# Attention weights times values for 96 heads of 1024 rows

A Trainium2 kernel in Tile, and a series of changes to it. Each change is traced through the code, then its result is given.

The 96 heads are handled four at a time as 24 quads, and each quad as two units of 16 row groups, so there are 48 units. Pool loads the attention weights and most of `v` as bf16; PE transposes the weights as pairs of bf16 in fp32 words, spreads `v` with a 0/1 matrix, multiplies, and transposes the product back. DVE and ACT share the copies out of PSUM into `at`, `vbf` and `ot`, and ACT copies the finished rows, except half of the last unit's, which DVE copies, into the ten-slot ring `osb`, whose slots 4 and 5 hold the first fp32 `v` pair at the start. Pool and SP store the quads from `osb`. Apart from the first `v` load and the closing lines on ACT, everything runs in one critical section, where hand-written semaphores with running counts order the engines.

## The reference

~~~python
import numpy as np
def setup_inputs():
    batch, n_heads, seq, head_dim = 8, 12, 1024, 64
    return {
        "attn_weights": np.random.randn(batch, n_heads, seq, seq).astype(np.float32),
        "v": np.random.randn(batch, n_heads, seq, head_dim).astype(np.float32),
    }
def reference(attn_weights: np.ndarray, v: np.ndarray) -> np.ndarray:
    return np.einsum('bhqs,bhsd->bhqd', attn_weights, v).astype(np.float32)
import numpy as _np_drawn
_drawn = setup_inputs
def setup_inputs():
    _np_drawn.random.seed(5946337)
    return _drawn()
~~~

## The kernel

This version passes the check below.

~~~python
from contextlib import ExitStack
import concourse.bass as bass
import concourse.tile as tile
from concourse import bass_utils, mybir
from concourse.bass import ds, ts
from concourse._compat import with_exitstack
@with_exitstack
def kernel_body(
    ctx: ExitStack,
    tc: tile.TileContext,
    attn_weights: bass.AP,
    v: bass.AP,
    out: bass.AP,
):
    nc = tc.nc
    fp32 = mybir.dt.float32
    bf16 = mybir.dt.bfloat16
    PE, DVE, ACT = (getattr(mybir.EngineType, x) for x in ("PE", "DVE", "Activation"))
    B, H, Q, S = attn_weights.shape
    D = v.shape[-1]
    NH = B * H
    P = 128
    VH = 4
    VP = P // VH
    G = Q // VP // 2
    GH = G // 2
    HP = P // 2
    KW = S // (2 * P)
    SB = S // P
    VB = S // VP // SB
    NV = NH // VH
    NU = 2 * NV
    HELD_FROM = NV - 8
    BY_SYNC = NV - 4
    NO = 8 + 2
    V_SLOT = 4
    HALVED = NU - 2
    TOGETHER = 8
    BURSTS = {8: ((0, 8),), 16: ((8, 2), (10, 6))}
    def slot(q):
        return q % NO
    attn_q = attn_weights.rearrange("b (hq four) (p r) s -> (b hq) (four p) (r s)", four=VH, p=VP)
    out_q = out.rearrange("b (hq four) (p r) d -> (b hq) (four p) (r d)", four=VH, p=VP)
    out_h = out.rearrange("b h q d -> (b h) q d")
    def out_n(q, fours):
        return out_h[ds(q * VH, fours * VH)].rearrange(
            "(n four) (p r) d -> (four p) n (r d)", four=VH, p=VP
        )
    v_2 = v.rearrange("b h q d -> (b h) q d").rearrange(
        "(hq two four) (p r) d -> hq (four p) two (r d)", two=2, four=VH, p=VP
    )
    def on_dve(g):
        return g % 8 in (0, 2, 4, 5, 7)
    def count_of(g):
        return sum(on_dve(x) == on_dve(g) for x in range(g + 1))
    PER_DVE = sum(on_dve(g) for g in range(G))
    PER_ACT = G - PER_DVE
    sem = tc.alloc_semaphore
    sb = lambda name, shape, dt: nc.alloc_sbuf_tensor(name, shape, dt).ap()
    ident = sb("ident", [P, P], fp32)
    spread = sb("spread", [P, VB, P], bf16)
    abf = [sb(f"abf{i}", [P, G, S], bf16) for i in range(2)]
    at = sb("at", [P, G, KW, P, 2], bf16)
    vr = sb("vr", [P, 2, VB, SB * D], bf16)
    vbf = sb("vbf", [P, SB, VH, D], bf16)
    ot = sb("ot", [P, GH, P], fp32)
    osb = sb("osb", [P, NO, 2 * G, D], fp32)
    v32 = osb[:, ds(V_SLOT, 2)].rearrange("p n r d -> p n (r d)")
    bank = [nc.alloc_psum_tensor(f"bank{i}", [P, 512], fp32).ap() for i in range(8)]
    pt = [b.rearrange("p (k j) -> p k j", k=KW) for b in bank[:4]]
    po = bank[4:6]
    px = bank[6:8]
    s_abf = [sem(f"s_abf{i}") for i in range(2)]
    s_second = {n: sem(f"s_second{n}") for n in range(HALVED, NU)}
    s_v0, s_v = sem("s_v0"), sem("s_v")
    s_osb = sem("s_osb")
    s_held, s_end = sem("s_held"), sem("s_end")
    s_t = {True: sem("s_t_dve"), False: sem("s_t_act")}
    s_sp = [sem("s_sp_dve"), sem("s_sp_act")]
    s_m = [sem("s_m_dve"), sem("s_m_act")]
    s_back = sem("s_back")
    s_cp = [sem(f"s_cp{g}") for g in range(G - 4)]
    s_last = [sem("s_last_dve"), sem("s_last_act")]
    s_ot = [sem(f"s_ot{h}") for h in range(2)]
    s_vbf = [sem(f"s_vbf{h}") for h in range(2)]
    s_out, s_fin = sem("s_out"), [sem("s_fin0"), sem("s_fin1")]
    s_memset, s_const, s_vr = sem("s_memset"), sem("s_const"), sem("s_vr")
    s_half, s_free = sem("s_half"), sem("s_free")
    nc.sync.dma_start(out=v32[:, 0], in_=v_2[0][:, 0])
    with tc.tile_critical(sync_engine=mybir.EngineType.Pool, no_gpsimd_drain=True):
        pe = nc.tensor
        def transpose_g(a, g, n):
            if g >= 4:
                pe.wait_ge(s_cp[g - 4], n)
            words = a[:, g].bitcast(fp32).rearrange("p (c k) -> p k c", k=KW)
            for k in range(KW):
                last = pe.matmul(
                    out=pt[g % 4][:, k],
                    lhsT=words[:, k],
                    rhs=ident,
                    is_transpose=True,
                    start=(k == 0),
                    stop=(k == KW - 1),
                )
            last.then_inc(s_t[on_dve(g)])
        def spread_v(two, banks):
            for h, ps in enumerate(banks):
                rows = ds(h * VP, VP)
                for b in range(VB):
                    last = pe.matmul(
                        out=ps,
                        lhsT=spread[rows, b],
                        rhs=vr[rows, two, b],
                        start=(b == 0),
                        stop=(b == VB - 1),
                    )
                last.then_inc(s_sp[h % 2])
        def transpose_back(parts=((0, 4, px[0]), (4, 4, px[1]))):
            for j0, jn, ps in parts:
                for j in range(jn):
                    last = pe.matmul(
                        out=ps[:, ds(j * P, P)],
                        lhsT=ot[:, j0 + j],
                        rhs=ident,
                        is_transpose=True,
                        start=(j == 0),
                        stop=(j == jn - 1),
                    )
                last.then_inc(s_back)
        def multiply(outs, h, half):
            n = 0
            for kw in range(KW):
                for par in range(2):
                    last = pe.matmul(
                        out=outs,
                        lhsT=vbf[:, 2 * kw + par, h],
                        rhs=at[:, ds(half * GH, GH), kw, ds(h * VP, VP), par],
                        start=(n == 0),
                        stop=(n == SB - 1),
                    )
                    n += 1
            return last
        def wait_both(s, n):
            for x in s:
                pe.wait_ge(x, n)
        def pe_unit(i, n, loaded, it):
            pe.wait_ge(*loaded)
            for g in range(G):
                if g == GH:
                    pe.wait_ge(s_half, n)
                transpose_g(abf[i], g, n)
            wait_both(s_ot, n)
            if i == 0:
                pe.wait_ge(s_vr, it)
                odd = pe.snap((it - 1) % 2)
                with pe.If(odd > 0):
                    spread_v(1, po + px)
                with pe.Else():
                    spread_v(0, po + px)
                wait_both(s_vbf, it * 2)
            transpose_back()
            wait_both(s_last, n)
            for hp in range(2):
                for h in range(2):
                    for half in range(2):
                        outs = po[hp][ds(half * D, D), ds(h * GH * VP, GH * VP)]
                        last = multiply(outs, 2 * hp + h, half)
                last.then_inc(s_m[hp])
        pe.wait_ge(s_const, 1 + VH)
        with nc.Fori(1, NV + 1, 1, engines=(PE,)) as it:
            loaded = pe.snap(it * 16)
            second = pe.snap(it * 2)
            first = pe.snap(second - 1)
            pe_unit(0, first, (s_abf[0], loaded), it)
            pe_unit(1, second, (s_abf[1], loaded), it)
        wait_both(s_ot, NU + 1)
        transpose_back()
        def engine(dve):
            eng = nc.vector if dve else nc.scalar
            copy = nc.vector.tensor_copy if dve else nc.scalar.copy
            per = PER_DVE if dve else PER_ACT
            e = 0 if dve else 1
            def spread_copy(h, ps, count):
                eng.wait_ge(s_sp[e], count)
                copy(
                    out=vbf[:, :, h], in_=ps.rearrange("p (k d) -> p k d", k=SB)
                ).then_inc(s_vbf[e])
            def back_copy(rows, j0, jn, ps, count):
                eng.wait_ge(s_back, count)
                return copy(
                    out=rows.rearrange("p (half j) d -> p j half d", half=2)[:, ds(j0, jn)],
                    in_=ps[:, ds(0, jn * P)].rearrange("p (j half d) -> p j half d", half=2, d=D),
                )
            def rows_of(n):
                return osb[:, slot(n // 2), ds(n % 2 * G, G)]
            def back_copies(rows, count, free=None):
                if free is not None:
                    eng.wait_ge(s_free, free)
                for k in range(2):
                    last = back_copy(rows, 4 * k, 4, px[k], count + k + 1)
                last.then_inc(s_out)
            def copy_g(g, count):
                eng.wait_ge(s_t[dve], count)
                ins = copy(
                    out=at[:, g].rearrange("c k j two -> c (k j two)"),
                    in_=bank[g % 4].bitcast(bf16),
                )
                if g < G - 4:
                    ins.then_inc(s_cp[g])
                elif g == (G - 1 if dve else G - 2):
                    ins.then_inc(s_last[e])
            def product(count):
                eng.wait_ge(s_m[e], count)
                copy(
                    out=ot.rearrange("c j (h p) -> c h j p", h=VH)[:, ds(2 * e, 2)],
                    in_=po[e].rearrange("c (h j p) -> c h j p", h=2, j=GH),
                ).then_inc(s_ot[e])
            mine = [g for g in range(G) if on_dve(g) == dve]
            def unit(n, base, rows, free):
                of_t, of_sp, of_back, of_m = base
                for g in mine:
                    copy_g(g, of_t + (n * per + count_of(g)))
                if n % 2 == 0:
                    spread_copy(e, po[e], of_sp + (n + 1))
                    spread_copy(2 + e, px[e], of_sp + (n + 2))
                if not dve:
                    back_copies(rows, of_back + 2 * n, free)
                product(of_m + (n + 1))
            un = 4
            with nc.Fori(1, NU // un + 1, 1, engines=(DVE if dve else ACT,)) as it:
                base = [eng.snap(it * (un * k) - un * k) for k in (per, 1, 2, 1)]
                if dve:
                    for n in range(un):
                        unit(n, base, None, None)
                else:
                    first = eng.snap((it * 2 - 2) % NO)
                    second = eng.snap((it * 2 - 1) % NO)
                    before = eng.snap((it * 2 + (NO - 3)) % NO)
                    free = eng.snap(it + 0)
                    for n, q in enumerate((before, first, first, second)):
                        rows = osb[:, ds(q, 1), ds((n - 1) % 2 * G, G)].rearrange(
                            "p one r d -> p (one r) d"
                        )
                        unit(n, base, rows, free if n == 1 else None)
            k = 1 - e
            back_copy(rows_of(NU - 1), 4 * k, 4, px[k], 2 * NU + k + 1).then_inc(s_fin[k])
        nc.vector.memset(ident, 0.0).then_inc(s_memset)
        nc.vector.memset(spread, 0.0).then_inc(s_memset)
        for h in range(2):
            nc.vector.memset(ot[:, :, ds(h * HP, HP)], 0.0).then_inc(s_ot[h])
        for half in range(2):
            last = nc.vector.tensor_copy(
                out=vr[:, 0, ds(half * (VB // 2), VB // 2)].rearrange("p b x -> p (b x)"),
                in_=v32[:, 0, ds(half * (SB * D * VB // 2), SB * D * VB // 2)],
            )
        last.then_inc(s_vr)
        engine(True)
        engine(False)
        nc.scalar.wait_ge(s_held, 16 * (BY_SYNC - HELD_FROM) // 2)
        pool = nc.gpsimd
        def load_attn(n):
            pieces = [(0, G)] if n < HALVED else [(0, GH), (GH, GH)]
            for g0, gn in pieces:
                pool.dma_start(
                    out=abf[n % 2][:, ds(g0, gn)].rearrange("p g s -> p (g s)"),
                    in_=attn_q[n // 2][:, ds((n % 2 * G + g0) * S, gn * S)],
                ).then_inc(s_abf[n % 2] if g0 == 0 else s_second[n], 16)
        def load_v(iv):
            pool.dma_start(
                out=vr.rearrange("p two b x -> p two (b x)"), in_=v_2[iv]
            ).then_inc(s_v, 16)
        def store(q, fours, eng, done):
            eng.wait_ge(s_out, 2 * (q + fours) + 1)
            at_slot = osb[:, ds(slot(q), fours)].rearrange("p n r d -> p n (r d)")
            eng.dma_start(
                out=out_n(q, fours), in_=at_slot,
                **({"single_packet": True} if eng is pool and fours == 2 else {}),
            ).then_inc(done, 16)
        def store_2(q):
            store(q, 2, pool, s_held)
        load_attn(0)
        load_attn(1)
        tc.wait_critical_data_deps()
        pool.wait_ge(s_memset, 2)
        pool.affine_select(
            out=ident,
            in_=ident,
            compare_op=mybir.AluOpType.not_equal,
            fill=1.0,
            base=0,
            pattern=[[-1, P]],
            channel_multiplier=1,
        ).then_inc(s_const)
        for h in range(VH):
            pool.wait_ge(s_const, h + 1)
            pool.affine_select(
                out=spread[ds(h * VP, VP)],
                in_=spread[ds(h * VP, VP)],
                compare_op=mybir.AluOpType.not_equal,
                fill=1.0,
                base=0,
                pattern=[[1, VB], [-1, P]],
                channel_multiplier=VB,
            ).then_inc(s_const)
        for n in range(NU - 2):
            q, i = n // 2, n % 2
            if i == 0 and q % 2 == 1 and q + 1 < NV:
                pool.wait_ge(s_sp[1], 2 * q + 2)
                load_v((q + 1) // 2)
            pool.wait_ge(s_t[True], (n + 1) * PER_DVE)
            load_attn(n + 2)
            if n == 0:
                pool.wait_ge(s_v0, 16)
                pool.tensor_copy(
                    out=vr[:, 1].rearrange("p b x -> p (b x)"), in_=v32[:, 1]
                ).then_inc(s_vr)
            if i == 0 and q % TOGETHER == 0 and 0 < q <= HELD_FROM:
                for q0, fours in BURSTS[q]:
                    store(q0, fours, pool, s_osb)
        for q in range(HELD_FROM, BY_SYNC, 2):
            store_2(q)
        pool.drain()
        nc.sync.dma_start(out=v32[:, 1], in_=v_2[0][:, 1]).then_inc(s_v0, 16)
        nc.sync.sem_inc(s_free, NO // 2)
        nc.sync.sem_inc(s_half, HALVED)
        for k in range(1, NV // 2):
            nc.sync.wait_ge(s_v, 16 * k)
            nc.sync.sem_inc(s_vr, 2)
            stored = 2 * (k - 1)
            if stored % TOGETHER == 0 and 0 < stored <= HELD_FROM:
                nc.sync.wait_ge(s_osb, 16 * sum(len(BURSTS[x]) for x in BURSTS if x <= stored))
                nc.sync.sem_inc(s_free, TOGETHER // 2)
        for n in range(HALVED, NU):
            nc.sync.wait_ge(s_second[n], 16)
            nc.sync.sem_inc(s_half)
        nc.sync.wait_ge(s_osb, 16 * sum(len(x) for x in BURSTS.values()))
        store(NV - 4, 2, nc.sync, s_end)
        store(NV - 2, 1, nc.sync, s_end)
        for k in range(2):
            nc.sync.wait_ge(s_fin[k], 1)
        nc.sync.wait_ge(s_out, NU)
        nc.sync.dma_start(
            out=out_q[NV - 1], in_=osb[:, slot(NV - 1)].rearrange("p r d -> p (r d)")
        ).then_inc(s_end, 16)
        landed = nc.scalar.alloc_register("landed")
        nc.scalar.reg_mov(landed, 16 * 3)
    tc.keep_in_program_order(nc.scalar.wait_ge(s_end, nc.scalar.snap(landed)))
    tc.keep_in_program_order(nc.scalar.sem_inc(s_end, 1))
_INS = ['attn_weights', 'v']
_OUTS = [((8, 12, 1024, 64), 'float32')]
def kernel(**inputs):
    import numpy as _np
    import concourse.bacc as _bacc
    import concourse.tile as _tile
    from concourse import mybir as _mybir
    from concourse.bass_utils import run_bass_kernel_spmd as _run
    nc = _bacc.Bacc("TRN2", target_bir_lowering=False, num_devices=1)
    arrays, args = {}, []
    for name in _INS:
        a = _np.ascontiguousarray(inputs[name])
        if a.dtype.kind in "iu":
            a = a.astype(_np.int64)
        arrays[f"in_{name}_dram"] = a
        args.append(nc.dram_tensor(f"in_{name}_dram", a.shape, _mybir.dt.from_np(a.dtype), kind="ExternalInput").ap())
    for i, (shape, dtype) in enumerate(_OUTS):
        dt = _mybir.dt.from_np(_np.dtype(dtype))
        args.append(nc.dram_tensor(f"out_{i}_dram", shape, dt, kind="ExternalOutput").ap())
    with _tile.TileContext(nc) as tc:
        kernel_body(tc, *args)
    r = _run(nc, [arrays], core_ids=[0])
    got = tuple(r.results[0][f"out_{i}_dram"] for i in range(len(_OUTS)))
    return got[0]
~~~

## The check

Each version is built for the chip and then run in the instruction-level simulator with its race detector on. The run must end, and the outputs must be finite and agree with the reference within bounds. A version can fail by a data race (a PSUM bank conflict among them), a semaphore race, a deadlock, NaN or inf, wrong values, a read of memory that it has not written, or a refusal by the build. The simulator fills memory that was never written with NaN and refuses most reads of bytes that still belong to an earlier tile. Tile gives a tile its slot at its first write; tiles of one tag take their slots in the order in which the code first writes them, while other ready work may be reordered; a deadlock over slots is found when the kernel is built.

## Change 1, to the kernel above

~~~diff
--- before.py
+++ after.py
@@ -34,18 +34,16 @@
     BY_SYNC = NV - 4
     NO = 8 + 2
     V_SLOT = 4
+    SECOND_V = (0, 96), (96, 22), (118, 10)
     HALVED = NU - 2
     TOGETHER = 8
-    BURSTS = {8: ((0, 8),), 16: ((8, 2), (10, 6))}
     def slot(q):
         return q % NO
     attn_q = attn_weights.rearrange("b (hq four) (p r) s -> (b hq) (four p) (r s)", four=VH, p=VP)
     out_q = out.rearrange("b (hq four) (p r) d -> (b hq) (four p) (r d)", four=VH, p=VP)
-    out_h = out.rearrange("b h q d -> (b h) q d")
-    def out_n(q, fours):
-        return out_h[ds(q * VH, fours * VH)].rearrange(
-            "(n four) (p r) d -> (four p) n (r d)", four=VH, p=VP
-        )
+    out_2 = out.rearrange("b h q d -> (b h) q d").rearrange(
+        "(hq two four) (p r) d -> hq (four p) two (r d)", two=2, four=VH, p=VP
+    )
     v_2 = v.rearrange("b h q d -> (b h) q d").rearrange(
         "(hq two four) (p r) d -> hq (four p) two (r d)", two=2, four=VH, p=VP
     )
@@ -73,7 +71,7 @@
     s_abf = [sem(f"s_abf{i}") for i in range(2)]
     s_second = {n: sem(f"s_second{n}") for n in range(HALVED, NU)}
     s_v0, s_v = sem("s_v0"), sem("s_v")
-    s_osb = sem("s_osb")
+    s_osb = [sem(f"s_osb{i}") for i in range(2)]
     s_held, s_end = sem("s_held"), sem("s_end")
     s_t = {True: sem("s_t_dve"), False: sem("s_t_act")}
     s_sp = [sem("s_sp_dve"), sem("s_sp_act")]
@@ -273,11 +271,12 @@
             eng.wait_ge(s_out, 2 * (q + fours) + 1)
             at_slot = osb[:, ds(slot(q), fours)].rearrange("p n r d -> p n (r d)")
             eng.dma_start(
-                out=out_n(q, fours), in_=at_slot,
-                **({"single_packet": True} if eng is pool and fours == 2 else {}),
+                out=out_2[q // 2] if fours == 2 else out_q[q],
+                in_=at_slot if fours == 2 else at_slot[:, 0],
+                **({"single_packet": True} if eng is pool else {}),
             ).then_inc(done, 16)
         def store_2(q):
-            store(q, 2, pool, s_held)
+            store(q, 2, pool, s_osb[q // 2 % 2] if q < HELD_FROM else s_held)
         load_attn(0)
         load_attn(1)
         tc.wait_critical_data_deps()
@@ -310,17 +309,19 @@
             pool.wait_ge(s_t[True], (n + 1) * PER_DVE)
             load_attn(n + 2)
             if n == 0:
-                pool.wait_ge(s_v0, 16)
+                pool.wait_ge(s_v0, 16 * len(SECOND_V))
                 pool.tensor_copy(
                     out=vr[:, 1].rearrange("p b x -> p (b x)"), in_=v32[:, 1]
                 ).then_inc(s_vr)
             if i == 0 and q % TOGETHER == 0 and 0 < q <= HELD_FROM:
-                for q0, fours in BURSTS[q]:
-                    store(q0, fours, pool, s_osb)
+                for first in range(q - TOGETHER, q, 2):
+                    store_2(first)
         for q in range(HELD_FROM, BY_SYNC, 2):
             store_2(q)
         pool.drain()
-        nc.sync.dma_start(out=v32[:, 1], in_=v_2[0][:, 1]).then_inc(s_v0, 16)
+        for p0, pn in SECOND_V:
+            rows = ds(p0, pn)
+            nc.sync.dma_start(out=v32[rows, 1], in_=v_2[0][rows, 1]).then_inc(s_v0, 16)
         nc.sync.sem_inc(s_free, NO // 2)
         nc.sync.sem_inc(s_half, HALVED)
         for k in range(1, NV // 2):
@@ -328,12 +329,14 @@
             nc.sync.sem_inc(s_vr, 2)
             stored = 2 * (k - 1)
             if stored % TOGETHER == 0 and 0 < stored <= HELD_FROM:
-                nc.sync.wait_ge(s_osb, 16 * sum(len(BURSTS[x]) for x in BURSTS if x <= stored))
+                for s in s_osb:
+                    nc.sync.wait_ge(s, 16 * (stored // 4))
                 nc.sync.sem_inc(s_free, TOGETHER // 2)
         for n in range(HALVED, NU):
             nc.sync.wait_ge(s_second[n], 16)
             nc.sync.sem_inc(s_half)
-        nc.sync.wait_ge(s_osb, 16 * sum(len(x) for x in BURSTS.values()))
+        for k in range(2):
+            nc.sync.wait_ge(s_osb[k], 16 * (HELD_FROM // 4))
         store(NV - 4, 2, nc.sync, s_end)
         store(NV - 2, 1, nc.sync, s_end)
         for k in range(2):
~~~

The change replaces the `BURSTS` stores with two-quad stores that alternate between two `s_osb` semaphores, and splits the load of `v32[:, 1]` into three partition ranges. Two things are to be checked: whether each count waited on in `s_osb` covers every store that read the `osb` slots then freed, and whether the `SECOND_V` ranges cover all partitions before `s_v0` releases the `tensor_copy`.

`store_2` gives the stores that begin at quads 0, 4, 8 and 12 to `s_osb[0]` and those that begin at quads 2, 6, 10 and 14 to `s_osb[1]`, 16 per store. With `stored` at 8, SP waits for 32 on each: quads 0 and 4, and quads 2 and 6, so slots 0 to 7 have been read. `s_free` then goes from 5 to 9 and admits quads 10 to 17, the ones that reuse those slots. Quad 8's store cannot fill that count. Pool issues it at `n` 32, behind `s_t[True]` at 330, and PE gets there only after ACT has passed unit 21, which needs `s_free` at 6. With `stored` at 16 the waits are 64, which takes all eight stores.

`SECOND_V` names partitions 0 to 95, 96 to 117 and 118 to 127, all 128 without overlap. Each load adds 16 to `s_v0`, nothing else adds to it, and `16 * len(SECOND_V)` is 48. Since 48 is the total, no piece can be missing when `pool.tensor_copy` reads `v32[:, 1]`.

Verdict: it passes the check.

Result: the version passed the check.

## Change 2, on top of change 1

~~~diff
--- before.py
+++ after.py
@@ -304,12 +304,13 @@
         for n in range(NU - 2):
             q, i = n // 2, n % 2
             if i == 0 and q % 2 == 1 and q + 1 < NV:
-                pool.wait_ge(s_sp[1], 2 * q + 2)
+                for s in s_sp:
+                    pool.wait_ge(s, 2 * q + 2)
                 load_v((q + 1) // 2)
             pool.wait_ge(s_t[True], (n + 1) * PER_DVE)
             load_attn(n + 2)
             if n == 0:
-                pool.wait_ge(s_v0, 16 * len(SECOND_V))
+                pool.wait_ge(s_v0, 16)
                 pool.tensor_copy(
                     out=vr[:, 1].rearrange("p b x -> p (b x)"), in_=v32[:, 1]
                 ).then_inc(s_vr)
~~~

The change makes `pool` wait on both `s_sp` semaphores before `load_v`, and sets the `s_v0` wait before the `tensor_copy` into `vr[:, 1]` to 16. Two things are to be checked: whether both `s_sp` counts are reached without depending on the load behind them, and whether that `s_v0` count means every `SECOND_V` piece of `v32[:, 1]` has landed.

`spread_v` adds 2 to each of `s_sp[0]` and `s_sp[1]` per quad, so after quad `q` both stand at `2 * q + 2`. For odd `q` from 3 up that spread reads a pair of `v` whose load was issued two quads earlier, at `q` 1 it reads the start-up pair, and unit `2 * q` was loaded at `n` equal to `2 * q - 2`. Neither lies behind the wait, so this place holds.

SP issues three loads of `v32[:, 1]`, over 96, 22 and 10 partitions, and each adds 16 to the one semaphore `s_v0`, which ends at 48. `pool.wait_ge(s_v0, 16)` asks for a third of that. No line on SP waits between the three issues, so all are in flight together. The Trainium skill's page "DMA: Bandwidth & Descriptors" states that completion is not FIFO per issuing engine.

The wait may therefore be met by any one of the three loads, with partitions of another piece still to land. `pool.tensor_copy` reads all 128 partitions of `v32[:, 1]`, and the preceding `s_t[True]` wait orders nothing against SP's loads. The wait on `s_v0` is a semaphore race.

Verdict: it fails with a semaphore race.

Result: the version failed with a semaphore race.

~~~text
SemaphoreRace: Pool (I-821) waits for semaphore $104 s_v0 >= 16, which can be met by SP (I-968) (incremented it to 16) and also by SP (I-970) (incremented it to 48): on hardware the wait may pass after either.
~~~

## Change 3, to the kernel above

~~~diff
--- before.py
+++ after.py
@@ -281,7 +281,7 @@
         load_attn(0)
         load_attn(1)
         tc.wait_critical_data_deps()
-        pool.wait_ge(s_memset, 2)
+        pool.wait_ge(s_const, 2)
         pool.affine_select(
             out=ident,
             in_=ident,
@@ -292,7 +292,7 @@
             channel_multiplier=1,
         ).then_inc(s_const)
         for h in range(VH):
-            pool.wait_ge(s_const, h + 1)
+            pool.wait_ge(s_const, h + 3)
             pool.affine_select(
                 out=spread[ds(h * VP, VP)],
                 in_=spread[ds(h * VP, VP)],
~~~

The change makes `pool` wait for `s_const` at 2 instead of `s_memset` before the `affine_select` on `ident`, and for `h + 3` before each one on `spread`. Two things are to be checked: whether `s_const` can reach 2 before the select on `ident` is issued, and whether the memsets of `ident` and `spread` are complete before the selects read them.

`s_const` has five increments in the kernel: one on the select of `ident` and one on each of the four selects of `spread`. All five are on `pool`, and all come after `pool.wait_ge(s_const, 2)` in its program order. The semaphore is 0 when Pool arrives, having issued `load_attn(0)` and `load_attn(1)` and no increment of it, so Pool waits for instructions of its own that stand behind the wait. Even after the first select the count would be 1, while the loop asks for `h + 3`, which is 3 at `h` 0.

The memsets of `ident` and `spread` add 2 to `s_memset`, and no line waits on it any more. That removes the order between DVE's writes and Pool's selects, a second fault, but no select is ever issued, so the first is met first.

The stop spreads. PE waits for `s_const` at `1 + VH`, which is 5. DVE and ACT wait at 1 for the first `s_t` increments from PE. SP waits for `s_v` at 16, which needs `load_v(1)` on Pool. The kernel deadlocks.

Verdict: it deadlocks.

Result: the version deadlocked.

~~~text
DeadlockException: Deadlock detected!
simulate(): machine quiescent with 7 timeline(s) still parked — deadlock:
  Core 0: PL waits for an instruction of its own.
  The program has branches, so an instruction said to be still to come may never run.
  Core 0: PL is stuck at I-801 (RegisterMove, just before kernel.py:285): s_const (Sem138) is 0 and must be >= 2. PL I-799 (TensorScalarAffineSelect, kernel.py:285) would add 1, but comes 2 instructions after this wait, on the same engine; 4 more instructions would add to it.
  Core 0: PE is stuck at I-60 (RegisterMove, just before kernel.py:97): s_const (Sem138) is 0 and must be >= 5. PL I-799 (TensorScalarAffineSelect, kernel.py:285) would add 1, but comes 2 instructions after I-801, where PL is stuck; 4 more instructions would add to it.
[cut]
~~~

## Change 4, on top of change 1

~~~diff
--- before.py
+++ after.py
@@ -304,7 +304,8 @@
         for n in range(NU - 2):
             q, i = n // 2, n % 2
             if i == 0 and q % 2 == 1 and q + 1 < NV:
-                pool.wait_ge(s_sp[1], 2 * q + 2)
+                for s in s_sp:
+                    pool.wait_ge(s, 2 * q + 2)
                 load_v((q + 1) // 2)
             pool.wait_ge(s_t[True], (n + 1) * PER_DVE)
             load_attn(n + 2)
~~~

The change makes `pool` wait for `2 * q + 2` on both semaphores of `s_sp`, instead of on `s_sp[1]` alone, before it issues `load_v`. Two things are to be checked: whether `spread_v` raises both semaphores to that count without needing a load queued behind the wait, and whether those counts cover every matmul that reads the `vr` contents being overwritten.

`spread_v` runs four values of `h` and ends each with `then_inc(s_sp[h % 2])`, so one quad adds 2 to each semaphore. Through quad `q` that gives 2(q+1), the `2 * q + 2` waited for. The spread belongs to unit `2 * q`, whose weights Pool loaded at `n` equal to `2 * q - 2`. PE's `s_vr` wait there is for `q + 1`. At `q` 1 DVE's and Pool's copies of the first pair supply it; at odd `q` from 3 up it needs `load_v((q - 1) // 2)`, issued at quad `q - 2`. ACT's `s_free` waits also rest on earlier Pool work: trip 6 needs the stores issued at `q` 8 and `load_v(5)` issued at `q` 9, and trip 10 needs the stores issued at `q` 16 and `load_v(9)` issued at `q` 17. Nothing needed stands behind the wait.

The only reads of `vr` are the `rhs=vr[rows, two, b]` operands. The load overwrites both halves, last read by quads `q - 1` and `q`. `s_sp[0]` closes `h` 0 and 2, and `s_sp[1]` closes `h` 1 and 3, each on the last `b`. The Trainium skill's page "TensorE: Matmul & The Clock Gate" states that matmuls complete in program order, so every earlier read is finished too.

Verdict: it passes the check.

Result: the version passed the check.

## Change 5, on top of change 4

~~~diff
--- before.py
+++ after.py
@@ -320,9 +320,7 @@
         for q in range(HELD_FROM, BY_SYNC, 2):
             store_2(q)
         pool.drain()
-        for p0, pn in SECOND_V:
-            rows = ds(p0, pn)
-            nc.sync.dma_start(out=v32[rows, 1], in_=v_2[0][rows, 1]).then_inc(s_v0, 16)
+        nc.sync.dma_start(out=v32[:, 1], in_=v_2[0][:, 1]).then_inc(s_v0, 16)
         nc.sync.sem_inc(s_free, NO // 2)
         nc.sync.sem_inc(s_half, HALVED)
         for k in range(1, NV // 2):
~~~

The change replaces the loop of loads over `SECOND_V` with one load of all partitions of `v32[:, 1]`, which adds 16 to `s_v0`. Two things are to be checked: whether `v32[:, 1]` is complete before `pool.tensor_copy` reads it into `vr[:, 1]`, and whether the increments of `s_v0` add up to the count for which `pool` waits.

One `nc.sync.dma_start` now writes all 128 partitions of `v32[:, 1]` and adds 16 to `s_v0`. That 16 is the full count of its only load, so the data does arrive whole, and nothing but Pool's copy touches its slot of `osb`, slot 5, until quad 5. The contents are not at fault.

`pool` still executes `pool.wait_ge(s_v0, 16 * len(SECOND_V))`, and `SECOND_V` still has three entries, so it asks for 48. No other line increments `s_v0`. It stops at 16, and Pool parks at `n` 0, after `load_attn(2)` and before the `tensor_copy` into `vr[:, 1]`.

That copy is the second increment of `s_vr`, which stays at DVE's 1. PE finishes its first trip, transposes unit 2 and parks at `pe.wait_ge(s_vr, it)` with `it` 2. The second spread never runs, so both `s_sp` semaphores stay at 2, while DVE and ACT wait for 3 in unit 2. SP waits for `s_v` at 16, which needs `load_v(1)`, on Pool behind the parked copy. No engine can move, and the run deadlocks.

Verdict: it deadlocks.

Result: the version deadlocked.

~~~text
DeadlockException: Deadlock detected!
simulate(): machine quiescent with 11 timeline(s) still parked — deadlock:
  The program has branches, so an instruction said to be still to come may never run.
  Core 0: PL is stuck at I-821 (TensorCopy, kernel.py:314): s_v0 (Sem104) is 16 and must be >= 48. Everything found on this core that adds to it has run; SP I-968 (DMACopy, kernel.py:323) is the last in program order.
  Core 0: SP is stuck at I-972 (EventSemaphore, just after kernel.py:323): s_v (Sem105) is 0 and must be >= 16. PL I-826 (DMACopy, kernel.py:267) would add 16, but comes 3 instructions after I-821, where PL is stuck; 10 more instructions would add to it.
[cut]
~~~
